# A change to a kernel

A Trainium2 kernel in raw Bass for eight cores. Each change is traced through the code before it is run; then its result is given, and at the end why.

## The inputs

From the reference program:

~~~python
D_MODEL = 1024
BATCH = 8
SEQ = 8192
DEPTH = 1
DEC_BATCH = 16
DEC_SEQ = 4096
PAST_LEN = 128
GRID_W = 64
N_MEM = 256
F_GROUPS = 4
F_GROUP_DIM = 96
F_WIDTH = F_GROUPS * F_GROUP_DIM
NA_HEADS = 6
NA_HEAD_DIM = 64
NA_WIDTH = NA_HEADS * NA_HEAD_DIM
CA_HEADS = 4
CA_HEAD_DIM = 64
CA_WIDTH = CA_HEADS * CA_HEAD_DIM
NA_KH_MAX = 8
NA_KW = 16
NA_QBLK = 16
NA_KBLK = 32
N_BRANCH = 3
IN_SPLITS = (F_WIDTH, F_WIDTH, 3 * NA_WIDTH, NA_WIDTH, CA_WIDTH, CA_WIDTH, N_BRANCH * D_MODEL)
IN_WIDTH = F_WIDTH * 2 + NA_WIDTH * 4 + CA_WIDTH * 2 + N_BRANCH * D_MODEL
EPS = 1e-6
NEG = -1e30
kernel_name = "hybrid_fnet_natten_memory_encoder"
def setup_inputs(seed: int = 0) -> dict:
    key = jax.random.key(seed)
    ks = jax.random.split(key, 16)
    f32 = jnp.float32
    nrm = lambda k, shape, s: jax.random.normal(k, shape, f32) * s
    return {
        "x_prompt": nrm(ks[0], (BATCH, SEQ, D_MODEL), 1.0),
        "x_sample": nrm(ks[1], (DEC_BATCH, DEC_SEQ, D_MODEL), 1.0),
        "mem_prompt": nrm(ks[2], (BATCH, N_MEM, D_MODEL), 1.0),
        "mem_sample": nrm(ks[3], (DEC_BATCH, N_MEM, D_MODEL), 1.0),
        "g_norm": 1.0 + nrm(ks[4], (DEPTH, D_MODEL), 0.02),
        "w_in": nrm(ks[5], (DEPTH, D_MODEL, IN_WIDTH), D_MODEL ** -0.5),
        "na_rpb": nrm(ks[6], (DEPTH, NA_HEADS, 2 * NA_KH_MAX - 1, 2 * NA_KW - 1), 0.1),
        "g_mem": 1.0 + nrm(ks[7], (DEPTH, D_MODEL), 0.02),
        "w_mem_kv": nrm(ks[8], (DEPTH, D_MODEL, 2 * CA_WIDTH), D_MODEL ** -0.5),
        "w_f_out": nrm(ks[9], (DEPTH, F_WIDTH, D_MODEL), F_WIDTH ** -0.5),
        "w_na_out": nrm(ks[10], (DEPTH, NA_WIDTH, D_MODEL), NA_WIDTH ** -0.5),
        "w_ca_out": nrm(ks[11], (DEPTH, CA_WIDTH, D_MODEL), CA_WIDTH ** -0.5),
        "w_out": nrm(ks[12], (DEPTH, D_MODEL, D_MODEL), D_MODEL ** -0.5),
        "g_final": 1.0 + nrm(ks[13], (D_MODEL,), 0.02),
    }
~~~

## The kernel

This version passes the check below. Parts that the changes do not touch are left out, as marked.

~~~python
import numpy as np
from contextlib import ExitStack
import concourse.bass as bass
import concourse.mybir as mybir
from concourse.bass_utils import run_bass_kernel_spmd
F32 = mybir.dt.float32
BF16 = mybir.dt.bfloat16
AF = mybir.ActivationFunctionType
ALU = mybir.AluOpType
D = 1024
EPS = 1e-6
NCORES = 8
GM_OFF = 2432
SLACK = 4.0
# ... lines 15 to 20 stand in the diff
    def __len__(self):
        return len(self.a)
    def push(self, x):
        a = self.a
        a.append(x)
        i = len(a) - 1
        while i > 0:
            p = (i - 1) >> 1
            if a[p] <= x:
# ... lines 30 to 52 left out
class Pool:
    def __init__(self, name, aps, psum=False, fifo=False):
        self.name = name
        self.aps = aps
        self.psum = psum
        self.fifo = fifo
        self.free = [(0.0, i) for i in range(len(aps))]
        self.prev = [[] for _ in aps]
        self.waiting = []
        self.nseq = 0
        self.nextseq = 0
        self.raw = set()
class Tile:
    __slots__ = ('pool', 'buf', 'seq', 'w', 'r', 'users', 'left', 'fin', 'free_t', 'prev', 'ap', 'sem', 'want')
    def __init__(self, pool=None, ap=None, sem=None):
        self.pool = pool
        self.ap = ap
        self.buf = None
        self.w = []
        self.r = []
        self.users = []
        self.left = 0
        self.fin = 0.0
        self.free_t = 0.0
        self.prev = []
        self.sem = sem
        self.seq = 0
        self.want = None
        if pool is not None:
            self.seq = pool.nseq
            pool.nseq += 1
    @property
    def a(self):
        return self.ap if self.pool is None else self.pool.aps[self.buf]
class Unit:
# ... lines 88 to 94 stand in the diff
        self.es = es
        self.psem = {e: es.enter_context(nc.semaphore('prog_' + e)) for e in ['pe', 'act', 'dve', 'pool']}
        self.dsem = {}
        self.units = []
        self.hint = 0.0
    def hop(self, a, b):
        if a.sem is not None:
            return 0.1
        if a.eng == b.eng:
            return 0.0 if a.eng == 'pe' else 0.07
        return 0.27 if a.eng == 'pe' else 0.14
    def op(self, eng, fns, cost, reads=(), writes=(), adds=(), alloc=(), after=(), dma=None, nbytes=0, hint=None, mode=0):
        u = Unit()
        u.mode = mode
        uid = len(self.units)
        deps = set(after)
        for t in reads:
            deps.update(t.w)
            if t.pool is not None and t.pool.psum:
                deps.update(t.r)
        for t in writes:
            deps.update(t.w)
            deps.update(t.r)
        deps.discard(uid)
        tiles = []
        for t in list(reads) + list(writes) + list(adds) + list(alloc):
            if t not in tiles:
                tiles.append(t)
        for t in reads:
            t.r.append(uid)
        for t in writes:
            t.w = [uid]
            t.r = []
        for t in adds:
            t.w.append(uid)
        for t in tiles:
            t.users.append(uid)
        u.eng = eng
        u.fns = fns if isinstance(fns, list) else [fns]
        u.deps = deps
        u.cost = cost
        u.sem = dma
        u.nbytes = nbytes
        u.hint = self.hint if hint is None else hint
        u.tiles = tiles
        u.writes = list(writes) + list(adds)
        u.users = []
        u.fin = None
        u.done = False
        self.units.append(u)
        return uid
    def dma(self, eng, out, in_, nbytes, sem, reads=(), writes=(), adds=(), after=(), hint=None):
        fn = lambda e, out=out, in_=in_: e.dma_start(out=out(), in_=in_())
        return self.op(eng, fn, 0.0, reads=reads, writes=writes, adds=adds, after=after, dma=sem, nbytes=nbytes, hint=hint)
# ... lines 149 to 159 left out
    def _order(self):
# ... lines 161 to 169 left out
        for i in range(n - 1, -1, -1):
# ... lines 171 to 176 left out
            if u.sem is not None:
# ... lines 178 to 191 left out
        while left:
# ... lines 193 to 221 left out
            late = 0.0
# ... lines 223 to 225 left out
            for t in need:
# ... lines 227 to 237 left out
                if t in u.writes and f[0] > late:
                    late = f[0]
# ... lines 240 to 242 left out
            for t in u.writes:
                if t.pool is not None and t.buf is not None and t.free_t > late:
                    late = t.free_t
# ... lines 246 to 259 left out
            if u.sem is not None:
# ... lines 261 to 303 left out
    def emit(self):
# ... lines 305 to 308 left out
        for u in U:
            if u.sem is not None:
                name, t = u.sem
                u.sem = name if t is None else '%s_%d' % (name, t.buf)
                if u.sem not in self.dsem:
                    self.dsem[u.sem] = self.es.enter_context(nc.semaphore('d_' + u.sem))
# ... lines 315 to 317 left out
        for e in self.ENG:
            for i in order[e]:
                u = U[i]
                if u.sem is not None:
# ... lines 322 to 327 left out
        for e in self.ENG:
            L = lists[e]
            wd = {}
            for i in order[e]:
# ... lines 332 to 342 left out
                for k, v in need.items():
# ... lines 344 to 347 left out
                    L.append(lambda en, sem=sem, v=v: en.wait_ge(sem, v))
                for fn in u.fns[:-1]:
                    L.append(fn)
                if u.sem is not None:
                    sem = self.dsem[u.sem]
                    L.append(lambda en, fn=u.fns[-1], sem=sem: fn(en).then_inc(sem, 16))
                else:
                    sem = self.psem[e]
                    L.append(lambda en, fn=u.fns[-1], sem=sem: fn(en).then_inc(sem, 1))
            for k, v in list(cnt.items()) + list(dcnt.items()):
                if v > 0 and wd.get(k, 0) < v:
                    wd[k] = v
                    sem = self.psem[k] if k in self.psem else self.dsem[k]
                    L.append(lambda en, sem=sem, v=v: en.wait_ge(sem, v))
# ... lines 362 to 382 left out
def c_act(n):
    return 0.172 + n / 1200.0
def c_dve(n, per=1.0):
    return 0.155 + n / (960.0 * per)
def c_mm(n):
    return max(n, 62) / 2400.0 + 0.0025
# ... lines 389 to 392 left out
def _consts():
# ... lines 394 to 398 left out
    for kind, L, nb in (('p', 128, 1), ('s', 64, 2)):
        H = L // 2 + 1
        N = 64 * L
        r = np.arange(L)
        sc = 1.0 / np.sqrt(96.0 * N)
# ... lines 404 to 449 left out
def build_nc():
    nc = bass.Bass("TRN2", target_bir_lowering=False)
    dt_in = lambda name, shape: nc.dram_tensor(name, list(shape), F32, kind="ExternalInput").ap()
    xp = dt_in("xp", [8192, D])
    xs = dt_in("xs", [2, 4096, D])
    mem = dt_in("mem", [3, 256, D])
# ... lines 456 to 458 left out
    w_1 = dt_in("w_1", [128, 8 * 384])
    w_a = dt_in("w_a", [128, 8 * 2432])
    w_b = dt_in("w_b", [128, 8 * 3072])
    w_kv = dt_in("w_kv", [128, 8 * 512])
    w_y = dt_in("w_y", [128, 8 * D])
    w_o = dt_in("w_o", [128, 8 * D])
    cst = {k: dt_in("c_" + k, v.shape) for k, v in _consts().items()}
    ebd = dt_in("eb", [128, 6 * 14 * 64])
    yp = nc.dram_tensor("yp", [8192, D], F32, kind="ExternalOutput").ap()
    ys = nc.dram_tensor("ys", [2, 4096, D], F32, kind="ExternalOutput").ap()
    yT = nc.dram_tensor("yT", [385, 16384], BF16).ap()
    kmd = nc.dram_tensor("kmd", [3, 128, 512], BF16).ap()
    vmd = nc.dram_tensor("vmd", [3, 128, 520], BF16).ap()
    with ExitStack() as es:
        T = Trk(nc, es)
        def at(name, off, shape, dt):
            return nc.alloc_sbuf_tensor_at(name, list(shape), dt, offset=BASE + off)
        places = []
        def size(shape, dt):
            return int(np.prod(shape[1:])) * (2 if dt == BF16 else 4)
        def static(name, off, shape, dt):
            places.append((name, off, size(shape, dt)))
            return Tile(ap=at(name, off, shape, dt)[:], sem=name)
        def pool(name, offs, shape, dt, **k):
            for o in offs:
                places.append((name, o, size(shape, dt)))
            return Pool(name, [at('%s_%d' % (name, i), o, shape, dt)[:] for i, o in enumerate(offs)], **k)
        pair_t = [es.enter_context(nc.psum_tensor("pp%d" % i, [128, 1024], F32)) for i in range(2)]
        banks = [p[:, i * 512:(i + 1) * 512] for p in pair_t for i in range(2)]
        banks += [es.enter_context(nc.psum_tensor("ps%d" % i, [128, 512], F32))[:] for i in range(4)]
        PS = Pool('ps', banks, psum=True)
# ... lines 490 to 504 stand in the diff
            o = sm[0]
            sm[0] += (nbytes + 31) // 32 * 32
            return static(name, o, shape, dt)
        ident = small('ident', 256, [128, 128], BF16)
        gn_t = small('gn_t', 32, [128, 8], F32)
        gmm_t = small('gmm_t', 32, [128, 8], F32)
# ... lines 511 to 516 stand in the diff
        o = o_Y
        Wf1 = static('Wf1', o, [128, 8, 384], BF16); o += 6144
        cs96 = static('cs96', o, [96, 98], BF16); o += 224
        WFT = pool('WfT', [o, o + 1024], [96, 4, 128], BF16); o += 2048
        Wkv = static('Wkv', o, [128, 8, 512], BF16); o += 8192
        MT = pool('memT', [o, o + 4096], [128, 8, 256], BF16); o += 8192
# ... lines 523 to 534 stand in the diff
            return 'act' if cp_ctr[0] % 2 else 'dve'
        def uids_of(*names):
            out = []
            for i, u in enumerate(T.units):
                for t in u.tiles:
                    if (t.pool is not None and t.pool.name in names) or (t.pool is None and t.sem in names):
                        out.append(i)
                        break
            return out
        known = {}
        def users_at(off, n):
            key = (frozenset(x[0] for x in places if x[1] < off + n and off < x[1] + x[2]), len(T.units))
# ... lines 547 to 549 left out
        def later(name, off, shape, dt):
            return Tile(pool2(name, [off], shape, dt))
        def pool2(name, offs, shape, dt, **k):
            used = [users_at(o, size(shape, dt)) for o in offs]
            p = pool(name, offs, shape, dt, **k)
            for i in range(len(offs)):
                T.occupy(p, i, used[i])
            return p
        def load_cast(X1, parts, src, pre):
            spans, o = [], 0
            for tl, ap, w, sc, sct in parts:
                spans.append((o, o + w, tl, ap, sc, sct))
                o += w
            for p0 in range(0, o, 2048):
                p1 = min(o, p0 + 2048)
                pre()
                s = Tile(X1)
                T.dma('sp', lambda s=s, p0=p0, p1=p1: s.a[:, 16:16 + p1 - p0], lambda p0=p0, p1=p1: src[:, p0:p1], (p1 - p0) * 512, (X1.name, s), writes=[s])
                for a0, a1, tl, ap, sc, sct in spans:
                    c0, c1 = max(a0, p0), min(a1, p1)
# ... lines 570 to 578 stand in the diff
            for i in range(len(p.aps)):
                t0 = Tile(p)
                t0.want = i
                p.raw.add(i)
                T.op('pool', lambda e, t0=t0: fn(e, t0), 0.3, writes=[t0], hint=hint)
        def transpose_h(xn, hT, eng, dst_ap=None, adds=()):
            b = bank()
            bv = lambda: b.a.bitcast(BF16).rearrange("p (k t) -> p k t", k=8)
            T.op('pe', [lambda e, k=k: e.transpose(out=bv()[:, k, :], in_=xn.a[:, k * 128:(k + 1) * 128], identity=ident.a) for k in range(8)],
                 8 * c_mm(128), reads=[xn, ident], writes=[b], alloc=[hT])
            dst = (lambda: hT.a) if dst_ap is None else dst_ap
            if eng == 'act':
                T.op('act', lambda e: e.activation(out=dst(), in_=bv(), func=AF.Copy), c_act(1024), reads=[b], adds=[hT])
            else:
                T.op('dve', lambda e: e.tensor_copy(out=dst(), in_=bv()), c_dve(1024, 2.0), reads=[b], adds=[hT])
        def transpose_dma(dst, dst_ap, src, src_ap, nbytes, sem):
            T.op('sp', lambda e: e.dma_start_transpose(out=dst_ap(), in_=src_ap()), 0.0, reads=[src], writes=[dst], dma=(sem, dst), nbytes=2 * nbytes)
        T.hint = -100.0
        T.op('dve', lambda e: e.memset(mh.a, -0.5), 0.1, writes=[mh])
        T.dma('sp', lambda: gn_t.a, lambda: gn[:, :], 4096, ('gn', None), writes=[gn_t])
# ... lines 599 to 607 stand in the diff
            bv = lambda b=b: b.a.bitcast(BF16).rearrange("p (k t) -> p k t", k=8)
            T.op('pe', [lambda e, k=k, g=g, bv=bv: e.transpose(out=bv()[0:96, g, :], in_=Wf1.a[:, k, g * 96:(g + 1) * 96], identity=ident.a) for g in range(4)],
                 4 * c_mm(128), reads=[Wf1, ident], writes=[b], alloc=[wt])
            copy_op(alt(), lambda wt=wt: wt.a, lambda bv=bv: bv()[0:96, 0:4, :], 512, [b], writes=[wt])
            b2 = bank()
            T.op('pe', [lambda e, g=g, wt=wt, b2=b2: e.matmul(b2.a[:, g * 98:(g + 1) * 98], lhsT=wt.a[:, g, :], rhs=cs96.a, start=True, stop=True) for g in range(4)],
                 4 * c_mm(98), reads=[wt, cs96], writes=[b2])
            copy_op(alt(), lambda k=k: Wp.a[:, k, :].rearrange("p (ri g j) -> p g ri j", ri=2, g=4), lambda b2=b2: b2.a[:, 0:392].rearrange("p (g ri j) -> p g ri j", g=4, ri=2), 392, [b2], adds=[Wp])
        T.dma('sp', lambda: sgn.a, lambda: cst['sgn'][:, :], 512, ('sgn', None), writes=[sgn], hint=20.0)
        T.dma('sp', lambda: gmm_t.a, lambda: gmm[:, :], 4096, ('gmm', None), writes=[gmm_t], hint=20.0)
        for k in ('p', 's'):
            T.dma('sp', lambda k=k: f1[k].a.bitcast(F32), lambda k=k: cst['f1_' + k][:, :], 32768, ('f1' + k, None), writes=[f1[k]], hint=60.0)
        def load_R(pool_, kind, hint):
            n = KINDS[kind]['H'] * 128
            R = Tile(pool_)
            T.dma('sp', lambda: R.a[:, 0, 0:n].bitcast(F32), lambda: cst['r_' + kind][:, :], n * 256, ('R' + kind, None), adds=[R], hint=hint)
            T.op('dve', lambda e: e.tensor_scalar(out=R.a[:, 1, 0:n], in0=R.a[:, 0, 0:n], scalar1=sgn.a[:, 0:1], scalar2=None, op0=ALU.mult), c_dve(n, 4.0), reads=[R, sgn], adds=[R], hint=hint)
            return R
# ... lines 626 to 636 stand in the diff
            vt = Tile(VMT)
            for hp in range(2):
                b = bank()
                T.op('pe', [lambda e, k=k, hp=hp, b=b: e.matmul(b.a[:, 0:256], lhsT=Wkv.a[:, k, hp * 128:(hp + 1) * 128], rhs=mt.a[:, k, :], start=(k == 0), stop=(k == 7)) for k in range(8)],
                     8 * c_mm(256), reads=[mt, Wkv], writes=[b], alloc=[kt])
                copy_op('act', lambda hp=hp: kt.a[:, hp, :], lambda b=b: b.a[:, 0:256], 256, [b], adds=[kt])
            T.op('pool', lambda e: e.memset(vt.a[:, :, :, 64:65], 1.0), 0.3, adds=[vt])
            for ck in range(2):
                b = bank()
                T.op('pe', [lambda e, k=k, ck=ck, b=b: e.matmul(b.a[:, 0:256], lhsT=mt.a[:, k, ck * 128:(ck + 1) * 128], rhs=Wkv.a[:, k, 256:512], start=(k == 0), stop=(k == 7)) for k in range(8)],
                     8 * c_mm(256), reads=[mt, Wkv], writes=[b], alloc=[vt])
                copy_op('dve', lambda ck=ck: vt.a[:, ck, :, 0:64], lambda b=b: b.a[:, 0:256].rearrange("p (h d) -> p h d", h=4), 256, [b], adds=[vt])
            T.dma('sp', lambda: kmd[mi], lambda: kt.a.rearrange("p a b -> p (a b)"), 131072, ('kmd%d' % mi, None), reads=[kt], writes=[kmdt[mi]])
            T.dma('sp', lambda: vmd[mi], lambda: vt.a.rearrange("p a b c -> p (a b c)"), 133120, ('vmd%d' % mi, None), reads=[vt], writes=[vmdt[mi]])
        kmdt = [Tile() for _ in range(3)]
        vmdt = [Tile() for _ in range(3)]
        xp_c = xp.rearrange("(r c) d -> r (c d)", c=64)
# ... lines 654 to 687 stand in the diff
            col0 = 0 if kind == 'p' else 8192
            Gs = []
            T.hint = base
            for q in range(2):
# ... lines 692 to 707 stand in the diff
                        for i in range(nk):
                            k1 = k0 + i
                            both = 0 < k1 < H - 1
                            rv = lambda s, k1=k1: R.a[:, :, (k1 * 2 + s) * 64:(k1 * 2 + s) * 64 + 64]
                            fns.append(lambda e, i=i, k1=k1, b=b, G=G, bb=bb, both=both, rv=rv: e.matmul(b.a[0:98, i * 128:(i + 1) * 128].rearrange("p (d k) -> p d k", d=2), lhsT=G.a[:, bb * L + k1, :], rhs=rv(0), start=True, stop=not both))
# ... lines 713 to 745 stand in the diff
        gf_t = later('gf_t', o_R + 29184, [128, D], F32)
        n = 6 * 14 * 64
# ... lines 748 to 761 stand in the diff
        WinB = [later('WinB%d' % k, o_G + 512 + 6144 * k if k < 4 else o_G + 25088 + 6144 * (k - 4), [128, 3072], BF16) for k in range(8)]
        Wo = later('Wo', o_Y + 16384, [128, 8, D], BF16)
        Wf = later('Wf', o_Y, [128, 3, D], BF16)
        Wn = later('Wn', o_Y + 6144, [128, 3, D], BF16)
        Wc = later('Wc', o_Y + 12288, [128, 2, D], BF16)
        t_W = t_F2 + 30
        T.hint = t_W
        wh = [t_W]
        def step():
            wh[0] += 1.0
# ... lines 772 to 779 stand in the diff
        XE = pool2('xe', [o_XN + 32], [128, D + 1], F32)
        XN = pool2('xn', [o_XN + 4160], [128, D + 1], BF16)
        HT = pool2('hT', [o_XN + 6240 + 2048 * i for i in range(4)], [128, 8, 128], BF16)
        YB = pool2('ybuf', [o_XN + 14432 + 768 * i for i in range(2)], [128, 384], BF16)
        PC = pool2('Pc', [o_XN + 15968], [128, D], BF16)
        QT = pool2('qT', [o_XN + 18016, o_D + 49664, o_R + 15552], [128, 384], BF16)
        P4 = pool2('Pn', [o_R + 1536 * i for i in range(6)], [128, 6, 128], BF16, fifo=True)
        P5 = pool2('P5', [o_R + 9216], [128, 6, 128], BF16)
        VR = pool2('Vr', [o_R + 10752 + 800 * i for i in range(6)], [128, 6, 65], BF16)
        FT = pool2('FT', [o_X + 20544 + 2048 * i for i in range(2)], [128, 3, 128], BF16)
        NT = pool2('NT', [o_X + 21312 + 2048 * i for i in range(2)], [128, 3, 128], BF16)
        CT = pool2('CT', [o_X + 22080 + 2048 * i for i in range(2)], [128, 2, 128], BF16)
        XL = pool2('xl', [o_X + 4128 * i for i in range(2)], [128, D + 1], F32)
        T2 = pool2('th2', [o_X + 8256 + 2048 * i for i in range(4)], [128, 512], F32)
        MG = pool2('mrg', [o_X + 16448], [128, D], BF16)
        MTP = pool2('mT', [o_X + 18496], [128, D], BF16)
        KM = pool2('KmT', [o_KM], [128, 2, 256], BF16)
        VM = pool2('Vm', [o_KM + 1024], [128, 2, 4, 65], BF16)
        init(VR, lambda e, t: e.memset(t.a[:, :, 64:65], 1.0), t_W)
        init(P5, lambda e, t: e.memset(t.a, 0.0), t_W)
# ... lines 800 to 807 left out
        def run_seq(xa, ya, yc0, nt, mi, g0):
# ... lines 809 to 813 left out
            H, K, V = {}, {}, {}
            def front(t):
                x = Tile(XE)
                T.dma('sp', lambda: x.a[:, 0:D], lambda: xa[t * 128:(t + 1) * 128, :], 524288, ('xe', x), writes=[x])
                xn = Tile(XN)
                h = H[t] = Tile(HT)
                ss = rms(x, lambda: x.a, xn, alloc=[h])
# ... lines 821 to 842 left out
            def tile(t):
# ... lines 844 to 855 left out
                for tau in taus:
# ... lines 857 to 863 left out
                    for hp in range(3):
                        for par in range(2):
                            bb = (b0, b1)[par]
                            fns.append(lambda e, hp=hp, par=par, bb=bb, kt=kt, m=m, qo=qo, n1=n1: e.matmul(bb.a[0:m, hp * n1:(hp + 1) * n1], lhsT=kt.a[64 * par:64 * par + 64, hp, 0:m], rhs=q.a[64 * par:64 * par + 64, hp * 128 + qo:hp * 128 + qo + n1], start=True, stop=True))
                    T.op('pe', fns, 6 * 0.0275, reads=[kt, q], writes=[b0, b1], alloc=[P], mode=1)
                    for par in range(2):
                        bb = (b0, b1)[par]
# ... lines 871 to 882 left out
                nk = len(taus)
# ... lines 884 to 898 left out
                for hp in range(2):
                    for ck in range(2):
                        for par in range(2):
                            bb = (b0, b1)[par]
                            fns.append(lambda e, hp=hp, ck=ck, par=par, bb=bb: e.matmul(bb.a[:, (hp * 2 + ck) * 128:(hp * 2 + ck + 1) * 128], lhsT=km.a[64 * par:64 * par + 64, hp, ck * 128:(ck + 1) * 128], rhs=qc.a[64 * par:64 * par + 64, hp * 128:(hp + 1) * 128], start=True, stop=True))
                T.op('pe', fns, 8 * 0.0275, reads=[km, qc], writes=[b0, b1], alloc=[pc], mode=1)
                for par in range(2):
                    bb = (b0, b1)[par]
# ... lines 907 to 924 left out
                xl = Tile(XL)
                T.dma('sp', lambda: xl.a[:, 0:D], lambda: xa[t * 128:(t + 1) * 128, :], 524288, ('xl', xl), writes=[xl])
                mrg = Tile(MG)
                for half in range(2):
                    acc = None
                    for bi, (act_, W_, nkc) in enumerate(((f_, Wf, 3), (n_, Wn, 3), (c_, Wc, 2))):
                        col = bi * 1024 + half * 512
                        t2 = Tile(T2)
                        bg = bank()
                        ug = T.op('pe', mm8(bg, 512, h, col, W=WinB), 8 * c_mm(512), reads=[h] + WinB, writes=[bg], alloc=[t2])
                        T.op('act', lambda e, t2=t2, bg=bg: e.activation(out=t2.a, in_=bg.a, func=AF.Tanh, scale=0.5), c_act(512), reads=[bg], writes=[t2])
                        by = bank()
                        T.op('pe', [lambda e, kc=kc, by=by, act_=act_, W_=W_, half=half, nkc=nkc: e.matmul(by.a, lhsT=act_.a[:, kc, :], rhs=W_.a[:, kc, half * 512:(half + 1) * 512], start=(kc == 0), stop=(kc == nkc - 1)) for kc in range(nkc)],
                             nkc * c_mm(512), reads=[act_, W_], writes=[by], after=[ug])
                        T.op('dve', lambda e, t2=t2, by=by: e.scalar_tensor_tensor(out=t2.a, in0=t2.a, scalar=1.0, in1=by.a, op0=ALU.add, op1=ALU.mult), c_dve(512), reads=[t2, by], writes=[t2])
                        if bi == 0:
                            acc = t2
                        elif bi == 1:
                            T.op('dve', lambda e, t2=t2, acc=acc: e.tensor_tensor(out=acc.a, in0=acc.a, in1=t2.a, op=ALU.add), c_dve(512), reads=[acc, t2], writes=[acc])
                        else:
                            T.op('dve', lambda e, t2=t2, acc=acc, half=half: e.tensor_tensor(out=mrg.a[:, half * 512:(half + 1) * 512], in0=acc.a, in1=t2.a, op=ALU.add), c_dve(512), reads=[acc, t2], adds=[mrg])
                mt = Tile(MTP)
                transpose_dma(mt, lambda: mt.a.rearrange("p (k t) -> p k t", k=8), mrg, lambda: mrg.a, 262144, 'mT')
                for half in range(2):
# ... lines 949 to 955 stand in the diff
                T.dma('pool', lambda: ya[t * 128:(t + 1) * 128, :], lambda: xl.a[:, 0:D], 524288, ('out', xl), reads=[xl])
            for t in range(nt + 3):
                if t < nt:
                    T.hint = t_B + (g0 + t + 1) * T0
                    front(t)
                if t >= 3:
                    T.hint = t_B + (g0 + t - 2) * T0
                    tile(t - 3)
        run_seq(xp, yp, 0, 64, 0, 0)
# ... lines 965 to 1002 left out
~~~

## The check

Each version is built for the chip and then run in the instruction-level simulator with its race detector on. The run must end, and the outputs must be finite and agree with the reference within bounds. A version can fail by a data race, a semaphore race, a deadlock, NaN or inf, wrong values, a read of memory that it has not written, or a refusal by the build. The simulator fills memory that was never written with NaN and refuses most reads of bytes that still belong to an earlier tile.

## Change 1, to the kernel above

~~~diff
--- before.py
+++ after.py
@@ -15,6 +15,8 @@
 OFF = dict(gf=0, q=384, k=768, v=1152, gna=1536, qca=1920, gca=2176)
 BASE = 16512
 EPSCOL = 32.0 * EPS ** 0.5
+EPS_HI = 0.03173828125
+EPS_LO = (EPSCOL ** 2 - EPS_HI ** 2) ** 0.5
 class Heap:
     def __init__(self):
         self.a = []
@@ -88,7 +90,7 @@
     __slots__ = ('eng', 'fns', 'deps', 'cost', 'sem', 'hint', 'tiles', 'writes', 'nbytes', 'users', 'ndep', 'ready', 'fin', 'done', 'dl', 'mode')
 class Trk:
     ENG = ['pe', 'act', 'dve', 'pool', 'sp']
-    DMA_RATE = 340e3
+    DMA_RATE = 315e3
     DMA_LAT = 2.2
     def __init__(self, nc, es):
         self.nc = nc
@@ -490,15 +492,18 @@
         PAIR = Pool('pair', [p[:] for p in pair_t], psum=True)
         bank = lambda: Tile(PS)
         o_D, o_G, o_X, o_XN, o_HT, o_WP, o_Y, o_R, o_SM = 0, 50176, 100352, 125216, 129312, 137760, 144032, 176800, 210080
-        D_pool = pool('Dsp', [o_D], [128, 196, 2, 64], BF16)
-        G_pool = [pool('G%d' % q, [o_G + q * 25088], [128, 128, 98], BF16) for q in range(2)]
+        D_all = at('D_all', o_D, [128, 196, 2, 64], BF16)[:]
+        D_pool = [Pool('Dsp%d' % q, [D_all[:, 98 * q:98 * q + 98]]) for q in range(2)]
+        places += [('Dsp%d' % q, o_D + 25088 * q, 25088) for q in range(2)]
+        G_pool = [pool('G0', [o_G], [128, 128, 98], BF16), None]
+        MX = pool('mx', [o_G + 25088 + 8288 * i for i in range(3)], [128, 2072], F32)
         Y_pool = pool('Yst', [o_Y], [128, 2, 8192], BF16)
         R_pool = pool('R', [o_R], [128, 2, 65 * 2 * 64], BF16)
-        x_at = [o_X + 8288 * i for i in range(3)] + [o_G + 25088 + 8288 * i for i in range(3)]
-        X1 = pool('x1', x_at, [128, 2072], F32)
-        XN1 = pool('xn1', [o_XN + 2048 * i for i in range(2)], [128, D], BF16)
-        HT1 = pool('h1T', [o_HT + 2048 * i for i in range(3)], [128, 8, 128], BF16)
-        junk = static('junk', o_HT + 6144, [128, D + 1], BF16)
+        x_at = [o_X + 4160 * i for i in range(6)]
+        X1 = pool('x1', x_at, [128, 2066], BF16)
+        XN1 = pool('xn1', [o_XN + 96 + 2048 * i for i in range(2)], [128, D], BF16)
+        HT1 = pool('h1T', [o_HT + 96 + 2048 * i for i in range(3)], [128, 8, 128], BF16)
+        junk = static('junk', o_HT + 6240, [128, D + 2], BF16)
         Wp = static('Wp', o_WP, [128, 8, 392], BF16)
         sm = [o_SM]
         def small(name, nbytes, shape, dt):
@@ -511,6 +516,7 @@
         sgn = small('sgn', 4, [128, 1], F32)
         mh = small('mh', 4, [128, 1], F32)
         SS = Pool('ss', [small('ss%d' % i, 4, [128, 1], F32).ap for i in range(4)])
+        S2 = Pool('ss2', [static('s2%d' % i, o_HT + 8320 + 32 * i, [128, 2], F32).ap for i in range(4)])
         RD = Pool('rden', [small('rd%d' % i, 24, [128, 6], F32).ap for i in range(4)])
         o_KM = sm[0]
         f1 = {k: static('f1_' + k, o_KM + 256 * i, [128, 128], BF16) for i, k in enumerate(('p', 's'))}
@@ -523,12 +529,12 @@
         KMT = pool('kmt', [o, o + 1024], [128, 2, 256], BF16); o += 2048
         VMT = pool('vmt', [o, o + 1056], [128, 2, 4, 65], BF16); o += 2112
         cp_ctr = [0]
-        def copy_op(eng, out, in_, n, reads, writes=(), adds=(), per=1.0, hint=None, scale=None):
+        def copy_op(eng, out, in_, n, reads, writes=(), adds=(), per=1.0, hint=None, scale=None, slow=1.0):
             if eng == 'act':
                 sc = 1.0 if scale is None else scale
-                return T.op('act', lambda e: e.activation(out=out(), in_=in_(), func=AF.Copy, scale=sc), c_act(n), reads=reads, writes=writes, adds=adds, hint=hint)
+                return T.op('act', lambda e: e.activation(out=out(), in_=in_(), func=AF.Copy, scale=sc), slow * c_act(n), reads=reads, writes=writes, adds=adds, hint=hint)
             if scale is None:
-                return T.op('dve', lambda e: e.tensor_copy(out=out(), in_=in_()), c_dve(n, per), reads=reads, writes=writes, adds=adds, hint=hint)
+                return T.op('dve', lambda e: e.tensor_copy(out=out(), in_=in_()), slow * c_dve(n, per), reads=reads, writes=writes, adds=adds, hint=hint)
             return T.op('dve', lambda e: e.tensor_scalar(out=out(), in0=in_(), scalar1=scale, scalar2=None, op0=ALU.mult), c_dve(n, per), reads=reads, writes=writes, adds=adds, hint=hint)
         def alt():
             cp_ctr[0] += 1
@@ -570,9 +576,9 @@
                     if c0 < c1:
                         copy_op(alt(), lambda ap=ap, c0=c0, c1=c1, a0=a0: ap()[:, c0 - a0:c1 - a0], lambda s=s, c0=c0, c1=c1, p0=p0: s.a[:, 16 + c0 - p0:16 + c1 - p0], c1 - c0,
                                 [s] + ([sct] if sct is not None else []), adds=[tl], per=2.0, scale=sc)
-        def rms(x, xv, jk, alloc=()):
+        def rms(x, xv, jk, alloc=(), n=None):
             ss = Tile(SS)
-            T.op('act', lambda e: e.activation(out=jk.a, in_=xv(), func=AF.Square, scale=1.0 / 32, accum_out=ss.a), c_act(1024) + 0.2, reads=[x], writes=[jk, ss], alloc=alloc)
+            T.op('act', lambda e: e.activation(out=jk.a if n is None else jk.a[:, 0:n], in_=xv(), func=AF.Square, scale=1.0 / 32, accum_out=ss.a), c_act(1024) + 0.2, reads=[x], writes=[jk, ss], alloc=alloc)
             T.op('pool', lambda e: e.tensor_tensor(out=ss.a, in0=ss.a, in1=mh.a, op=ALU.pow), 0.62, reads=[ss, mh], writes=[ss])
             return ss
         def init(p, fn, hint=None):
@@ -599,9 +605,10 @@
         T.dma('sp', lambda: ident.a.bitcast(F32), lambda: cst['ident'][:, :], 32768, ('ident', None), writes=[ident])
         T.dma('sp', lambda: cs96.a.bitcast(F32), lambda: cst['cs96'][:, :], 18816, ('cs96', None), writes=[cs96])
         def eps_cols(p, hint):
-            init(p, lambda e, t: [e.memset(t.a[:, 0:16], EPSCOL), e.memset(t.a[:, 2064:2072], EPSCOL)][1], hint)
-        eps_cols(X1, -100.0)
-        load_cast(X1, [(Wf1, lambda k=k: Wf1.a[:, k, :], 384, gn_t.a[:, k:k + 1], gn_t) for k in range(8)], w_1, lambda: None)
+            init(p, lambda e, t: [e.memset(t.a[:, o:o + 1], v) for o, v in ((14, EPS_HI), (15, EPS_LO), (2064, EPS_HI), (2065, EPS_LO))][3], hint)
+        init(MX, lambda e, t: [e.memset(t.a[:, 0:16], EPSCOL), e.memset(t.a[:, 2064:2072], EPSCOL)][1])
+        eps_cols(X1, -90.0)
+        load_cast(MX, [(Wf1, lambda k=k: Wf1.a[:, k, :], 384, gn_t.a[:, k:k + 1], gn_t) for k in range(8)], w_1, lambda: None)
         for k in range(8):
             b = bank()
             wt = Tile(WFT)
@@ -626,11 +633,11 @@
         def memory(mi, hint):
             T.hint = hint
             mt = Tile(MT)
-            x = Tile(X1)
-            T.dma('sp', lambda: x.a[:, 16:2064], lambda: mem[mi].rearrange("(p two) d -> p (two d)", two=2), 1048576, ('x1', x), writes=[x])
+            x = Tile(MX)
+            T.dma('sp', lambda: x.a[:, 16:2064], lambda: mem[mi].rearrange("(p two) d -> p (two d)", two=2), 1048576, ('mx', x), writes=[x])
             for i in range(2):
                 xn = Tile(XN1)
-                ss = rms(x, lambda i=i: x.a[:, 15 + 1025 * i:1040 + 1025 * i], junk)
+                ss = rms(x, lambda i=i: x.a[:, 15 + 1025 * i:1040 + 1025 * i], junk, n=D + 1)
                 T.op('dve', lambda e, xn=xn, ss=ss, i=i: e.tensor_scalar(out=xn.a, in0=x.a[:, 16 + D * i:16 + D * i + D], scalar1=ss.a, scalar2=None, op0=ALU.mult), c_dve(1024, 1.7), reads=[x, ss], writes=[xn])
                 transpose_h(xn, mt, 'dve', dst_ap=lambda i=i: mt.a[:, :, i * 128:(i + 1) * 128])
             kt = Tile(KMT)
@@ -654,34 +661,30 @@
         xs_c = xs.rearrange("b (r c) d -> (b r) (c d)", c=64)
         TA = 1.85
         def stage_A(kind, base, X1):
-            Dt = Tile(D_pool)
+            Dt = [Tile(D_pool[q]) for q in range(2)]
             src = xp_c if kind == 'p' else xs_c
             for c in range(64):
                 T.hint = base + (c + 1) * TA
                 half = c % 2
                 if half == 0:
-                    x = Tile(X1)
-                    T.dma('sp', lambda x=x: x.a[:, 16:2064], lambda c=c: src[:, c * D:(c + 2) * D], 1048576, (X1.name, x), writes=[x])
-                xn = Tile(XN1)
-                ss = rms(x, lambda x=x, half=half: x.a[:, 15 + 1025 * half:1040 + 1025 * half], junk)
-                T.op('dve', lambda e, x=x, xn=xn, ss=ss, half=half: e.tensor_scalar(out=xn.a, in0=x.a[:, 16 + D * half:16 + D * half + D], scalar1=ss.a, scalar2=None, op0=ALU.mult), c_dve(1024, 1.7), reads=[x, ss], writes=[xn])
+                    x, ss, pp = Tile(X1), Tile(S2), Tile(PAIR)
+                    T.dma('pool', lambda x=x: x.a[:, 16:2064], lambda c=c: src[:, c * D:(c + 2) * D], 1048576, (X1.name, x), writes=[x])
+                T.op('act', lambda e, x=x, ss=ss, half=half: e.activation(out=junk.a, in_=x.a[:, 14 + 1026 * half:1040 + 1026 * half], func=AF.Square, scale=1.0 / 32, accum_out=ss.a[:, half:half + 1]), c_act(1024) + 0.2, reads=[x], writes=[junk], adds=[ss])
                 h = Tile(HT1)
-                transpose_h(xn, h, 'dve')
-                if half == 0:
-                    pp = Tile(PAIR)
+                bt = bank()
+                bv = lambda bt=bt: bt.a.bitcast(BF16).rearrange("p (k t) -> p k t", k=8)
+                T.op('pe', [lambda e, k=k, x=x, bv=bv, half=half: e.transpose(out=bv()[:, k, :], in_=x.a[:, 16 + D * half + k * 128:16 + D * half + (k + 1) * 128], identity=ident.a) for k in range(8)],
+                     8 * c_mm(128), reads=[x, ident], writes=[bt], alloc=[h])
+                T.op('dve', lambda e, h=h, bv=bv: e.tensor_copy(out=h.a, in_=bv()), 0.69, reads=[bt], writes=[h])
                 T.op('pe', [lambda e, k=k, h=h, pp=pp, half=half: e.matmul(pp.a[:, half * 512:half * 512 + 392], lhsT=h.a[:, k, :], rhs=Wp.a[:, k, :], start=(k == 0), stop=(k == 7)) for k in range(8)],
-                     8 * c_mm(392), reads=[h, Wp], adds=[pp])
+                     8 * c_mm(392), reads=[h, Wp], adds=[pp], alloc=Dt)
                 if half == 1:
-                    eng = 'dve' if (c // 2) % 3 == 0 else 'act'
-                    dst = lambda c=c: Dt.a.rearrange("p j ri c -> p ri j c")[:, :, :, c - 1:c + 1]
-                    srcp = lambda pp=pp: pp.a.rearrange("p (c x) -> p c x", c=2)[:, :, 0:392].rearrange("p c (ri j) -> p ri j c", ri=2)
-                    if eng == 'act':
-                        T.op('act', lambda e, dst=dst, srcp=srcp: e.activation(out=dst(), in_=srcp(), func=AF.Copy), 0.86, reads=[pp], adds=[Dt])
-                    else:
-                        T.op('dve', lambda e, dst=dst, srcp=srcp: e.tensor_copy(out=dst(), in_=srcp()), 0.98, reads=[pp], adds=[Dt])
+                    T.op('pool', lambda e, ss=ss: e.tensor_tensor(out=ss.a, in0=ss.a, in1=mh.a.broadcast_to([128, 2]), op=ALU.pow), 0.75, reads=[mh, ss], writes=[ss])
+                    T.op('dve', lambda e, c=c, pp=pp, ss=ss: e.tensor_tensor(out=D_all.rearrange("p j ri c -> p ri j c")[:, :, :, c - 1:c + 1], in0=pp.a.rearrange("p (c x) -> p c x", c=2)[:, :, 0:392].rearrange("p c (ri j) -> p ri j c", ri=2),
+                                                                            in1=ss.a.unsqueeze(1).unsqueeze(1).broadcast_to([128, 2, 196, 2]), op=ALU.mult), 0.98, reads=[pp, ss], adds=Dt)
             return Dt
         ydt = {'p': Tile(), 's': Tile()}
-        def stage_F(kind, Dt, R, base):
+        def stage_F(kind, Dt, R, base, late, spread):
             L, H = KINDS[kind]['L'], KINDS[kind]['H']
             nb = 128 // L
             S = 64 * L
@@ -692,16 +695,20 @@
                 G = Tile(G_pool[q])
                 Gs.append(G)
                 for c0 in range(0, 98, 4):
+                    T.hint += 0.4
                     nch = min(4, 98 - c0)
                     b = bank()
-                    T.op('pe', [lambda e, i=i, c0=c0, q=q, b=b: e.matmul(b.a[:, i * 128:(i + 1) * 128], lhsT=Dt.a[:, q * 98 + c0 + i, :, :].rearrange("p ri c -> p (ri c)"), rhs=f1[kind].a, start=True, stop=True) for i in range(nch)],
-                         nch * c_mm(128), reads=[Dt, f1[kind]], writes=[b], alloc=[G])
+                    T.op('pe', [lambda e, i=i, c0=c0, q=q, b=b: e.matmul(b.a[:, i * 128:(i + 1) * 128], lhsT=Dt[q].a[:, c0 + i, :, :].rearrange("p ri c -> p (ri c)"), rhs=f1[kind].a, start=True, stop=True) for i in range(nch)],
+                         nch * c_mm(128), reads=[Dt[q], f1[kind]], writes=[b], alloc=[G])
                     copy_op(alt(), lambda G=G, c0=c0, nch=nch: G.a[:, :, c0:c0 + nch], lambda b=b, nch=nch: b.a[:, 0:nch * 128].rearrange("p (c k) -> p k c", c=nch), nch * 128, [b], adds=[G])
             for q in range(2):
                 G = Gs[q]
-                Y = Tile(Y_pool)
+                Y = Tile(Y_pool) if nb == 1 else None
                 for bb in range(nb):
+                    if nb == 2:
+                        Y = Tile(YS)
                     for k0 in range(0, H, 4):
+                        T.hint = late + spread * (q + (bb + k0 / H) / nb)
                         nk = min(4, H - k0)
                         b = bank()
                         fns = []
@@ -713,33 +720,36 @@
                             if both:
                                 fns.append(lambda e, i=i, k1=k1, b=b, G=G, bb=bb, rv=rv: e.matmul(b.a[0:98, i * 128:(i + 1) * 128].rearrange("p (d k) -> p d k", d=2), lhsT=G.a[:, bb * L + H + k1 - 1, :], rhs=rv(1), start=False, stop=True))
                         T.op('pe', fns, len(fns) * c_mm(128), reads=[G, R], writes=[b], alloc=[Y])
-                        yv = lambda Y=Y, bb=bb: Y.a[0:98, :, bb * S:(bb + 1) * S].rearrange("p d (k2 k1) -> p d k2 k1", k1=L)
-                        copy_op(alt(), lambda yv=yv, k0=k0, nk=nk: yv()[:, :, :, k0:k0 + nk], lambda b=b, nk=nk: b.a[0:98, 0:nk * 128].rearrange("p (k d q) -> p d q k", k=nk, d=2), nk * 128, [b], adds=[Y])
+                        yv = lambda Y=Y, bb=bb: Y.a[0:98, :, :].rearrange("p d (k2 k1) -> p d k2 k1", k1=L)
+                        copy_op(alt(), lambda yv=yv, k0=k0, nk=nk: yv()[:, :, :, k0:k0 + nk], lambda b=b, nk=nk: b.a[0:98, 0:nk * 128].rearrange("p (k d q) -> p d q k", k=nk, d=2), nk * 128, [b], adds=[Y], slow=1.3)
                         a0, a1 = max(k0, 1), min(k0 + nk, H - 1)
                         if a1 > a0:
                             stop = L - a1
-                            copy_op(alt(), lambda yv=yv, a0=a0, stop=stop: yv()[:, ::-1, ::-1, L - a0:stop:-1], lambda b=b, nk=nk, a0=a0, a1=a1, k0=k0: b.a[0:98, 0:nk * 128].rearrange("p (k d q) -> p d q k", k=nk, d=2)[:, :, :, a0 - k0:a1 - k0], (a1 - a0) * 128, [b], adds=[Y])
-                T.dma('sp', lambda q=q: yT[q * 98:(q + 1) * 98, col0:col0 + 8192], lambda Y=Y: Y.a[0:98, 0, :], 98 * 16384, ('yTd', None), reads=[Y], adds=[ydt[kind]])
-                for gi in range(2):
-                    r0 = 196 + (2 * q + gi) * 47
-                    T.dma('sp', lambda r0=r0: yT[r0:r0 + 48, col0:col0 + 8192], lambda Y=Y, gi=gi: Y.a[1 + 49 * gi:49 + 49 * gi, 1, :], 48 * 16384, ('yTm%d' % gi, None), reads=[Y], writes=[ydt[kind]])
+                            copy_op(alt(), lambda yv=yv, a0=a0, stop=stop: yv()[:, ::-1, ::-1, L - a0:stop:-1], lambda b=b, nk=nk, a0=a0, a1=a1, k0=k0: b.a[0:98, 0:nk * 128].rearrange("p (k d q) -> p d q k", k=nk, d=2)[:, :, :, a0 - k0:a1 - k0], (a1 - a0) * 128, [b], adds=[Y], slow=1.3)
+                    c0 = col0 + bb * S
+                    T.dma('sp', lambda q=q, c0=c0: yT[q * 98:(q + 1) * 98, c0:c0 + S], lambda Y=Y: Y.a[0:98, 0, :], 98 * S * 2, ('yTd%d%d' % (q, bb), None), reads=[Y], adds=[ydt[kind]])
+                    for gi in range(2):
+                        r0 = 196 + (2 * q + gi) * 47
+                        T.dma('sp', lambda r0=r0, c0=c0: yT[r0:r0 + 48, c0:c0 + S], lambda Y=Y, gi=gi: Y.a[1 + 49 * gi:49 + 49 * gi, 1, :], 48 * S * 2, ('yTm%d%d%d' % (gi, q, bb), None), reads=[Y], writes=[ydt[kind]])
         t_F = 64 * TA + 25.0
         Rp = load_R(R_pool, 'p', t_F - 20)
         Dp = stage_A('p', 15.0, X1)
-        T.hint = 120.0
-        load_cast(X1, [(Wkv, lambda k=k: Wkv.a[:, k, :], 512, gmm_t.a[:, k:k + 1], gmm_t) for k in range(8)], w_kv, lambda: None)
+        T.hint = 70.0
+        load_cast(MX, [(Wkv, lambda k=k: Wkv.a[:, k, :], 512, gmm_t.a[:, k:k + 1], gmm_t) for k in range(8)], w_kv, lambda: None)
         for mi in range(3):
-            memory(mi, 130.0 + 12 * mi)
+            memory(mi, 85.0 + 14 * mi)
         early = [Wf1, cs96, Wkv]
         pools0 = {}
+        G_pool[1] = pool2('G1', [o_G + 25088], [128, 128, 98], BF16)
         T.occupy(Y_pool, 0, uids_of('Wf1', 'cs96', 'Wkv', 'WfT', 'memT', 'kmt', 'vmt'))
-        stage_F('p', Dp, Rp, t_F + 45)
+        stage_F('p', Dp, Rp, t_F + 10, t_F + 60, 40)
         RS_pool = pool('Rs', [o_R], [128, 2, 33 * 2 * 64], BF16)
         T.occupy(RS_pool, 0, uids_of('R'))
         Rs = load_R(RS_pool, 's', t_F + 100)
-        X2 = pool2('x2', x_at, [128, 2072], F32)
+        X2 = pool2('x2', x_at, [128, 2066], BF16)
+        MX2 = pool2('mx2', [o_G + 25088 + 8288 * i for i in range(3)], [128, 2072], F32)
         eps_cols(X2, t_F)
-        Ds = stage_A('s', t_F + 15, X2)
+        Ds = stage_A('s', t_F + 5, X2)
         t_F2 = t_F + 15 + 64 * TA
         Tful = later('Tful', o_R + 16896, [128, 6, 14, 64], BF16)
         Tm2 = later('Tm2', o_R + 27648, [128, 6, 2, 64], BF16)
@@ -748,14 +758,15 @@
         T.hint = t_F + 130
         T.dma('sp', lambda: gf_t.a, lambda: gfin[:, :], 524288, ('gf', None), writes=[gf_t])
         for o in range(0, n, 1792):
-            s = Tile(X2)
-            T.dma('sp', lambda s=s: s.a[:, 16:1808], lambda o=o: ebd[:, o:o + 1792], 917504, ('x2', s), writes=[s])
+            s = Tile(MX2)
+            T.dma('sp', lambda s=s: s.a[:, 16:1808], lambda o=o: ebd[:, o:o + 1792], 917504, ('mx2', s), writes=[s])
             T.op('act', lambda e, s=s, o=o: e.activation(out=Tful.a.rearrange("p h j q -> p (h j q)")[:, o:o + 1792], in_=s.a[:, 16:1808], func=AF.Exp), c_act(1792), reads=[s], adds=[Tful])
         T.op('dve', lambda e: e.tensor_copy(out=Tm2.a, in_=Tful.a[:, :, 10:12, :]), c_dve(768, 2.0), reads=[Tful], writes=[Tm2])
         T.op('dve', lambda e: e.memset(Tm2.a[0:64, :, 1, :], 0.0), 0.4, writes=[Tm2])
         STG = pool2('stg', [o_X + 8288 * i for i in range(3)], [128, 2072], F32)
         G_pool[1] = pool2('G1s', [o_G + 25088], [128, 128, 98], BF16)
-        stage_F('s', Ds, Rs, t_F2 + 45)
+        YS = pool2('YS', [o_Y, o_Y + 16384], [128, 2, 4096], BF16)
+        stage_F('s', Ds, Rs, t_F2 - 40, t_F2 - 0, 5.0)
         for i in range(4):
             T.occupy(PS, i, uids_of('pair'))
         WinA = [later('WinA%d' % k, o_D + 4864 * k, [128, 2432], BF16) for k in range(8)]
@@ -772,8 +783,11 @@
             T.hint = wh[0]
         load_cast(STG, [(WinA[k], lambda k=k: WinA[k].a, 2432, gn_t.a[:, k:k + 1], gn_t) for k in range(8)], w_a, step)
         load_cast(STG, [(WinB[k], lambda k=k: WinB[k].a, 3072, gn_t.a[:, k:k + 1], gn_t) for k in range(8)], w_b, step)
-        load_cast(STG, [(t, lambda t=t, k=k: t.a[:, k, :], D, 0.5, None) for t, n in ((Wf, 3), (Wn, 3), (Wc, 2)) for k in range(n)], w_y, step)
-        load_cast(STG, [(Wo, lambda k=k: Wo.a[:, k, :], D, 0.5, None) for k in range(8)], w_o, step)
+        for W, wd, o, n in ((Wf, w_y, 0, 3), (Wn, w_y, 3, 3), (Wc, w_y, 6, 2), (Wo, w_o, 0, 8)):
+            for k in range(0, n, 2):
+                step()
+                m = min(2, n - k)
+                T.dma('pool', lambda W=W, k=k, m=m: W.a[:, k:k + m, :].rearrange("p k d -> p (k d)"), lambda wd=wd, o=o, k=k, m=m: wd[:, (o + k) * D:(o + k + m) * D], m * 524288, (W.pool.name, None), adds=[W])
         KT = pool2('kT', [o_D + 38912 + 768 * i for i in range(6)], [128, 3, 128], BF16)
         TH = pool2('th', [o_D + 43520 + 1536 * i for i in range(3)], [128, 384], F32)
         AB = pool2('act_b', [o_D + 48128 + 768 * i for i in range(2)], [128, 384], BF16)
@@ -949,7 +963,7 @@
                     ob = bank()
                     T.op('pe', [lambda e, k=k, half=half, ob=ob: e.matmul(ob.a, lhsT=mt.a[:, k * 128:(k + 1) * 128], rhs=Wo.a[:, k, half * 512:(half + 1) * 512], start=(k == 0), stop=(k == 7)) for k in range(8)],
                          8 * c_mm(512), reads=[mt, Wo], writes=[ob])
-                    T.op('dve', lambda e, half=half, ob=ob: e.tensor_tensor(out=xl.a[:, half * 512:(half + 1) * 512], in0=xl.a[:, half * 512:(half + 1) * 512], in1=ob.a, op=ALU.add), c_dve(512), reads=[xl, ob], writes=[xl])
+                    T.op('dve', lambda e, half=half, ob=ob: e.scalar_tensor_tensor(out=xl.a[:, half * 512:(half + 1) * 512], in0=ob.a, scalar=0.25, in1=xl.a[:, half * 512:(half + 1) * 512], op0=ALU.mult, op1=ALU.add), c_dve(512), reads=[xl, ob], writes=[xl])
                 jk = Tile(XN)
                 ss = rms(xl, lambda: xl.a, jk)
                 T.op('dve', lambda e: e.scalar_tensor_tensor(out=xl.a[:, 0:D], in0=xl.a[:, 0:D], scalar=ss.a, in1=gf_t.a, op0=ALU.mult, op1=ALU.mult), c_dve(1024) + 0.07, reads=[xl, ss, gf_t], writes=[xl])
~~~

### Trace

1. Hunks in order.
- Constants `EPS_HI`, `EPS_LO`; `DMA_RATE` is a cost-model number.
- `D_pool` splits into two halves of `D_all`; new fp32 pool `MX` lies under G1; `X1` becomes six bf16 slots; `XN1`, `HT1`, `junk` move by 96 bytes; `junk` is 1026 wide.
- New pool `S2` at `o_HT + 8320`.
- `copy_op` gains the cost factor `slow`; `rms` gains `n`.
- eps columns for `X1` and `MX`; the `Wf1` staging and `memory` move to `MX`.
- `stage_A`: casting DMA on `pool`, transposes from raw x, scaling applied at the `pp` evacuation.
- `stage_F`: `Dt[q]`, per-batch `YS` tiles, per-(q, bb) DMA semaphores.
- Main order: G1, `X2`, `MX2`, `YS` through `pool2`.
- `Wf`, `Wn`, `Wc`, `Wo` are loaded by casting DMA without the 0.5; the residual add takes `scalar=0.25`.

2. Layout in bytes. An `X1` slot is 4132 bytes at stride 4160. The last slot starts at 100352 + 20800 = 121152 and ends at 125284. `XN1` starts at 125312 and ends at 129408. `HT1` runs from 129408 to 135552. `junk` starts at 129312 + 6240 = 135552, takes 2052 bytes and ends at 137604. `S2` starts at 137632 and ends at 137736, below `o_WP` = 137760. `MX` takes 3 × 8288 = 24864 ≤ 25088. `YS` is 2 × 16384 = 32768 = `o_R - o_Y`. Each D half is 98 × 128 × 2 = 25088 bytes. Nothing overlaps among tiles live together.

3. Are the eps columns written before they are read? Half 0 reads columns 14:1040 and half 1 reads 1040:2066, 1026 each, matching `junk`. The DMA fills 16:2064; the memsets fill 14, 15, 2064 and 2065, in both `X1` and `X2`. Value: EPSCOL² = 0.001024, EPS_HI² = 0.00100732, so EPS_LO² is positive. `EPS_HI` = 65/2048 is exact in bf16. `memory` reads 1025 columns of `MX` (15:1040, 1040:2065) into `junk[:, 0:1025]`, and `init(MX, ...)` writes 0:16 and 2064:2072. `MX2` is read only at 16:1808, which its DMA writes. All covered.

4. Four memsets stand in one unit, and only the last carries the increment. They write distinct columns. The Trainium skill page "GPSIMD Engine Reference" has each core serve its own 16 partitions in every instruction, and none of these memsets reads another's output. The memsets add no hazard among themselves.

5. The casting DMAs are issued from `pool`. The Trainium skill page "DMA: Bandwidth & Descriptors" ties a cast during DMA to the GpSimd queue, so the engine is right. Each x load moves 128 rows of 2048 elements. Its semaphore is `'%s_%d' % (name, t.buf)`, one per slot, and a slot holds one DMA in flight until its readers finish.

6. `stage_A`, trips c = 0, 1. The Square at c = 0 adds `ss[:, 0]` and at c = 1 adds `ss[:, 1]`; consecutive Squares are ordered by `writes=[junk]`. The `pow` has `reads=[mh, ss], writes=[ss]`, so it depends on both. The DVE multiply reads `ss.w` = [pow] and both `pp` matmul groups, which sit in columns 0:392 and 512:904, two separate banks. It has one PSUM input and writes D columns `c - 1:c + 1`: 0:2 first, 30:32 at c = 31, 62:64 at c = 63. Row r of x stays partition r through transpose and matmul, so scaling after the matmul equals scaling before it. The shapes [128, 2, 196, 2] agree on all three operands.

7. Is the write through `D_all` ordered against the p-stage readers? It carries `adds=Dt` for both halves, and each half has a single buffer. Reuse in stage s waits on the previous users through the pool mechanism; those lines are left out. The flattened j index q × 98 + c0 + i matches `Dt[q].a[:, c0 + i]`.

8. Aliasing of G1's region. G1 is created after `memory`, so `users_at` includes every `MX` user. `MX2` is created after `stage_F('p')`, and `G1s` after the `MX2` loads. `X2` follows `X1`, and `STG` follows `X2`. `YS` is created before `stage_F('s')` runs and picks up `Yst` and the early tiles; `Wo`, `Wf`, `Wn`, `Wc` come later and see the `YS` places. `XE` at `o_XN + 32` and `HT` cover the `S2` bytes, and `S2` is in `places` as statics s20 to s23. `uids_of` matches by pool name, and the pool is named 'ss2', so the `ss` tiles do not match those place names. Does `YB`/`HT` then overwrite `S2` unordered? `HT` slot 3 spans 137600 to 139648, which includes `S2`, four bytes of `junk` and `Wp`. It therefore waits on all `Wp` matmuls and all Squares, but not directly on the last `pow` or multiply. The first write of `h` needs `xn`; later `HT` slots follow `front`, whose pipeline needs `WinA`, placed over D after `stage_F('s')` reads. Whether the h write of tile 3 is itself ordered depends on left-out lines; the `XE` and `XN` single slots chain tiles, and `K`/`V` work is not shown. This stays a possible race.

9. `yT` stores. For kind p, S = 8192 and bb = 0, so the copy covers all of Y. For kind s, S = 4096 and c0 = 8192, then 12288. The name 'yTd00' serves p and s once each; the s DMA reads a `YS` tile that waits on all `Yst` users, so the two are never in flight together. The overlapping `yTm` rows are chained by `writes=[ydt[kind]]`.

10. Weight loads. The semaphore is `(W.pool.name, None)`, one name per weight. `Wo` gets four DMAs (k = 0, 2, 4, 6), `Wf` and `Wn` two each (m = 2, then 1), `Wc` one. All use `adds=[W]`, which creates no dependency between them, so they are in flight together on one semaphore. Which waits use it? Every reader has `reads=[mt, Wo]` or `reads=[act_, W_]` and depends on all of `t.w`, so the wait is for the total: 64 for `Wo`, 32 for `Wf` and `Wn`. A total can be met only when every increment has arrived. The same skill page warns against partial counts, and none is shown among the readers; the lines that reduce `need` are left out. The final waits also use totals.

11. Scale. Before, 0.5 in each branch weight and 0.5 in `Wo` gave 0.25 on `ob`. The path from `by` through `mrg` to `ob` is linear, so `ob × 0.25 + xl` is the same sum. The `scalar_tensor_tensor` has one PSUM input and an fp32 SBUF output. Rounding x to bf16 before the norm is comparable with the old bf16 `xn`.

12. Slots and semaphore count. `PAIR` aliases banks 0 to 3, and each c takes one `bt` bank as before. New semaphores come to about 6 more x slots, 6 for `MX`/`MX2`, 9 more `yT` names and 4 weights, small against the 256 on the core, of which some are reserved.

13. Weighing. No fault is certain from the printed lines. The `S2` name mismatch of step 8 is the leading possible fault: a reuse of those bytes by `HT` slot 3 that is ordered after the last Squares and `Wp` matmuls but not visibly after the final `pow` and multiply, which would be a data race if no transitive wait covers it. Second come the shared weight semaphores, closed by `deps.update(t.w)` giving total waits. The riskiest new access otherwise is the `D_all` multiply, closed by `reads=[pp, ss], adds=Dt`. The forecast is a pass, with moderate confidence.

Verdict before the run: it passes the check (chance of passing: 57 in 100).

### Result

The version passed the check. It also gave the right result on a Trainium2 chip.

## Why change 1 passed

A near version failed with a semaphore race:

~~~text
SemaphoreRace: SP (I-63232) waits for semaphore $127 d_yTd >= 48, which can be met by SP (I-63222) (incremented it to 48) and also by SP (I-63225) (incremented it to 64): on hardware the wait may pass after either.
~~~

From that version to this one:

~~~diff
--- before.py
+++ after.py
@@ -728,8 +728,8 @@
                             copy_op(alt(), lambda yv=yv, a0=a0, stop=stop: yv()[:, ::-1, ::-1, L - a0:stop:-1], lambda b=b, nk=nk, a0=a0, a1=a1, k0=k0: b.a[0:98, 0:nk * 128].rearrange("p (k d q) -> p d q k", k=nk, d=2)[:, :, :, a0 - k0:a1 - k0], (a1 - a0) * 128, [b], adds=[Y], slow=1.3)
                     c0 = col0 + bb * S
-                    T.dma('sp', lambda q=q, c0=c0: yT[q * 98:(q + 1) * 98, c0:c0 + S], lambda Y=Y: Y.a[0:98, 0, :], 98 * S * 2, ('yTd', None), reads=[Y], adds=[ydt[kind]])
+                    T.dma('sp', lambda q=q, c0=c0: yT[q * 98:(q + 1) * 98, c0:c0 + S], lambda Y=Y: Y.a[0:98, 0, :], 98 * S * 2, ('yTd%d%d' % (q, bb), None), reads=[Y], adds=[ydt[kind]])
                     for gi in range(2):
                         r0 = 196 + (2 * q + gi) * 47
-                        T.dma('sp', lambda r0=r0, c0=c0: yT[r0:r0 + 48, c0:c0 + S], lambda Y=Y, gi=gi: Y.a[1 + 49 * gi:49 + 49 * gi, 1, :], 48 * S * 2, ('yTm%d' % gi, None), reads=[Y], writes=[ydt[kind]])
+                        T.dma('sp', lambda r0=r0, c0=c0: yT[r0:r0 + 48, c0:c0 + S], lambda Y=Y, gi=gi: Y.a[1 + 49 * gi:49 + 49 * gi, 1, :], 48 * S * 2, ('yTm%d%d%d' % (gi, q, bb), None), reads=[Y], writes=[ydt[kind]])
         t_F = 64 * TA + 25.0
         Rp = load_R(R_pool, 'p', t_F - 20)
~~~

The easiest place to break was the `yT` store in `stage_F`. The change moves it inside the `bb` loop and gives kind s two `YS` slots, so stores from different slots can be in flight together. The `yTd` store carries `adds=[ydt[kind]]`, and `adds` creates no dependency on other writers.

In the near version all these stores shared `('yTd', None)`. Kind p brings it to 32, and the four s stores, at 16 each, bring it to 48, 64, 80 and 96. The message has I-63232 waiting for `d_yTd >= 48`, which I-63222 or I-63225 can meet. These are likely the (q=0, bb=0) and (q=0, bb=1) stores, with the wait belonging to the first `yTm` store, whose `writes=[ydt[kind]]` depends on the first.

The rule comes from the Trainium skill, "DMA: Bandwidth & Descriptors", and the message agrees: with two DMAs in flight on one semaphore, the later one's completions can fill the earlier one's count.

The kernel before the change was protected by the single `Y_pool` buffer: the next store could not start until all users of the previous Y had finished. Here `'yTd%d%d' % (q, bb)` gives each s store its own semaphore. A name shared with kind p is reused only after the `YS` slot has waited on the `Yst` users. Renaming `yTd` alone: not run.

The trace in hindsight. Step 9 decided it: per-(q, bb) names, where a name that kind p also uses is reused by s only after the `Yst` users finish. It did not spell out the two `YS` stores in flight together, and step 13 ranked other accesses as riskier.

Step 12 is false in one count, "about 6 more x slots": `X1` and `X2` had six slots each before, so the x slots add no names. Its "9 more `yT` names" is right: 4 `yTd` and 8 `yTm` are 12, against 3 before.

Step 8 is false where it says that `XE` covers the `S2` bytes: `XE` starts at 125248 and takes 4100 bytes, so it ends at 129348, below 137632. Only `HT` slot 3 reaches them.

Steps 7, 8 and 10 rested on left-out lines. The `S2` doubt of step 8 and the shared weight semaphores raised no race in this run's schedule.

To carry over. When a change gives a stored tile a second buffer or splits one store into several, check every DMA semaphore name those stores share: a wait below the total is sound only if each increment that it does not count is ordered after the wait or after the increments that it counts.
